# A change to a kernel

A Trainium2 kernel in raw Bass. Each change is traced through the code before it is run; then its result is given, and at the end why.

## The inputs

From the reference program:

~~~python
D_MODEL = 1024
BATCH = 1
SEQ = 1024
DEPTH = 2
SSM_HEADS = 16
SSM_HEAD_DIM = 64
SSM_INNER = SSM_HEADS * SSM_HEAD_DIM
SSM_GROUPS = 2
SSM_STATE = 128
SSM_CONV = 5
SSM_CHUNK = 128
SSM_XBC = SSM_INNER + 2 * SSM_GROUPS * SSM_STATE
POOL_WIDTH = D_MODEL
POOL_WINDOWS = (2, 4, 8, 16)
POOL_GROUP = POOL_WIDTH // len(POOL_WINDOWS)
EVEN_IN = SSM_INNER + SSM_XBC + 2 * SSM_HEADS + POOL_WIDTH
EVEN_MIX = SSM_INNER + POOL_WIDTH
ATT_HEADS = 8
ATT_HEAD_DIM = 64
ATT_BLOCK = 128
REL_BUCKETS = 32
REL_MAX_DIST = 128
FF = 2816
FF_CONV = 3
EPS = 1e-6
N_EVEN = (DEPTH + 1) // 2
N_ODD = DEPTH // 2
kernel_name = 'hybrid_ssd_pool_diffattn_encoder'
~~~

The reference program's inputs, by name, type and shape:

~~~text
x: float32 [1, 1024, 1024]
c: float32 [1, 1024]
norm_g: float32 [2, 4, 1024]
w_ada: float32 [2, 1024, 6144]
b_ada: float32 [2, 6144]
e_w_in: float32 [1, 1024, 3616]
e_conv_w: float32 [1, 5, 1536]
e_conv_b: float32 [1, 1536]
e_dt_bias: float32 [1, 2, 16]
e_a_log: float32 [1, 2, 16]
e_d_skip: float32 [1, 16]
e_ssm_norm: float32 [1, 1024]
e_pool_w: float32 [1, 4, 256, 256]
e_pool_scale: float32 [1, 1024]
e_w_out: float32 [1, 2048, 1024]
o_w_qkv: float32 [1, 1024, 3072]
o_lam_q1: float32 [1, 64]
o_lam_k1: float32 [1, 64]
o_lam_q2: float32 [1, 64]
o_lam_k2: float32 [1, 64]
o_subln: float32 [1, 128]
o_w_o: float32 [1, 1024, 1024]
rel_table: float32 [32, 8]
f_w_up: float32 [2, 1024, 5632]
f_conv_w: float32 [2, 3, 2816]
f_conv_b: float32 [2, 2816]
f_w_down: float32 [2, 2816, 1024]
~~~

## The kernel

This version passes the check below. Parts that the changes do not touch are left out, as marked.

~~~python
from contextlib import ExitStack, contextmanager
import numpy as np
import concourse.bass as bass
from concourse import mybir
P = 128
SEQ = 1024
D = 1024
KT = D // P
CH = SEQ // P
HALF = 512
SSM_HEADS, SSM_HEAD_DIM, SSM_GROUPS, SSM_STATE = 16, 64, 2, 128
HPG = SSM_HEADS // SSM_GROUPS
# ... lines 13 to 15 left out
FF = 2816
# ... lines 17 to 26 left out
ds = bass.ds
P_BADA, P_C, P_SSMN, P_PSC, P_SUBLN = 0, 96, 104, 112, 120
P_NG, P_CW = 0, 64
P_FCW, P_FCB, P_CB = 0, 66, 110
U_DT, U_U, U_XS, U_Z = 0, 1, 9, 21
U_OUTB, U_OUTA = 29, 37
# ... lines 33 to 40 stand in the diff
    def at(self, back=0):
        v = (self.n - back) * self.unit
        return v if self.i is None else v + self.i * (self.per * self.unit)
# ... lines 44 to 47 left out
def loop(eng, count, ticks=()):
    starts = []
    with eng.Fori(0, count) as i:
        for t, per in ticks:
# ... lines 52 to 54 left out
    for (t, per), s in zip(ticks, starts):
        assert t.n - s == per, (t.sem, t.n - s, per)
        t.n, t.i = s + per * count, None
def build(nc, io, out, stop="end", dbg=None):
    ctx = ExitStack()
    with ctx:
        base = (nc.sbuf_base + 31) // 32 * 32
        KB = 1024
        def at(name, kb, shape, dt=F32):
            return nc.alloc_sbuf_tensor_at(name, shape, dt, offset=base + int(kb * KB))
        def sem(name):
            return ctx.enter_context(nc.semaphore(name))
        X = at("x_res", 0, [P, KT, SEQ])
        Hh = at("h_hi", 32, [P, KT, SEQ], F32R)
        Hl = at("h_lo", 64, [P, KT, SEQ], F32R)
# ... lines 70 to 72 left out
        AR = 120
        sq = at("sq", AR, [P, 2, SEQ])
# ... lines 75 to 84 stand in the diff
        UPW = 1040
        up = at("pool_in", AR, [P, 2, UPW])
# ... lines 87 to 92 left out
        MS = AR + 82
        ident = at("ident", MS, [P, P])
        ones = at("ones", MS + 0.5, [P, P])
        par = at("params", MS + 1, [P, 4, P])
        mods = at("mods", MS + 3, [P, 96])
        coef = at("coef", MS + 3.375, [P, 8, 8])
        cs_c = at("silu_c", MS + 3.625, [P, 8])
        std = at("std", MS + 3.6875, [P, 8])
        rs = at("rstd", MS + 3.75, [P, 8])
# ... lines 102 to 107 stand in the diff
        def scratch(name, shape):
            return nc.dram_tensor(name, shape, F32, kind="Internal").ap()
        z_dram = scratch("z_scratch", [KT, P, SEQ])
        yp_dram = scratch("yp_scratch", [KT, P, SEQ])
# ... lines 112 to 114 left out
        f_dram = scratch("bias_scratch", [ATT_HEADS, 2048])
        skew_dram = scratch("skew_scratch", [ATT_HEADS, P, STRIP])
# ... lines 117 to 128 stand in the diff
        s_small = sem("dve_small_done")
        s_pconst = sem("pool_const_loaded")
# ... lines 131 to 133 left out
        s_yps = [sem("yp_saved0"), sem("yp_saved1")]
        s_dts = sem("dt_saved")
# ... lines 136 to 142 stand in the diff
            s, nk = u0 % 2, src.shape[1]
            if u0 >= 2:
                sp.wait_ge(s_lo, u0 - 1 + 2 * i)
            sp.dma_start(w_raw[:, s, :].rearrange("p (k c) -> p k c", k=nk), src).then_inc(s_loaded[s], 16)
        def split_hi(act, u0, i=0):
            s = u0 % 2
            act.wait_ge(s_loaded[s], 16 * (u0 // 2 + 1) + 16 * i)
            if u0 >= 2:
                act.wait_ge(s_used, u0 - 1 + 2 * i)
            act.activation(w_hi[:, s], w_raw[:, s], ACT.Copy).then_inc(s_hi, 1)
        def split_lo(dve, u0, i=0):
            s = u0 % 2
            dve.wait_ge(s_hi, u0 + 1 + 2 * i)
            dve.tensor_tensor(w_lo[:, s], w_raw[:, s], w_hi[:, s].bitcast(F32), ALU.subtract).then_inc(s_lo, 1)
        def gemm_tile(pe, u0, ps, nk=KT, cw=P, m=0, rh=None, rl=None, k_wait=None):
            s = u0 % 2
            for k in range(nk):
                if k_wait:
                    k_wait(k)
                wh = w_hi[:, s, k * cw + m * P:k * cw + m * P + P]
                wl = w_lo[:, s, k * cw + m * P:k * cw + m * P + P]
                for n in range(2):
                    o, c = ps[:, n * HALF:(n + 1) * HALF], slice(n * HALF, (n + 1) * HALF)
                    pe.matmul(o, wh, rh[:, k, c], start=(k == 0), stop=False)
                    pe.matmul(o, wh, rl[:, k, c], start=False, stop=False)
                for n in range(2):
                    o, c = ps[:, n * HALF:(n + 1) * HALF], slice(n * HALF, (n + 1) * HALF)
                    last = pe.matmul(o, wl, rh[:, k, c], start=False, stop=(k == nk - 1))
            return last
        phases = {}
        def barrier(eng, who):
            phases[who] = phases.get(who, 0) + 1
            eng.drain().then_inc(s_phase, 1)
            eng.wait_ge(s_phase, 4 * phases[who])
# ... lines 177 to 187 stand in the diff
            act.activation(std[:, 0:8], pM[:, 1, 0:8], ACT.Sqrt, bias=eps[:, 0:1], scale=1.0 / D).then_inc(s_std, 1)
        def stats_pe(pe):
            a, r, = tick("pe", s_sq), tick("pe", s_rs)
            for k in range(KT):
# ... lines 192 to 197 left out
            for c in range(CH):
                last = pe.matmul(pM[:, 0, c * P:(c + 1) * P], rs[:, c:c + 1].to_broadcast([P, P]), ident[:],
                                 start=True, stop=True)
            last.then_inc(s_R, 1)
        def stats_dve(dve):
# ... lines 203 to 210 stand in the diff
                if k < KT:
                    if k >= 2:
                        dve.wait_ge(s_t2, u.at() + k - 1)
                    dve.tensor_tensor(t1[:, k % 2], src[:, k], pM[:, 0], ALU.mult).then_inc(s_t1, 1)
                if k >= 1:
                    dve.wait_ge(s_nh, h.next())
                    dve.tensor_tensor(Hl[:, k - 1], t2[:, (k - 1) % 2], Hh[:, k - 1].bitcast(F32), ALU.subtract).then_inc(s_nl, 1)
            u.next(KT)
            t.next(KT)
        def norm_pool(pool, a, b):
            t, l = tick("pool", s_t1), tick("pool", s_nl)
            for k in range(KT):
                pool.wait_ge(s_t1, t.next())
                if k >= 2:
# ... lines 225 to 232 stand in the diff
                act.activation(Hh[:, k], t2[:, k % 2], ACT.Copy).then_inc(s_nh, 1)
        def residual_dve(dve, g):
# ... lines 235 to 237 left out
            for k in range(KT + 1):
                if k < KT:
                    dve.tensor_tensor(t1[:, k % 2], O[:, k], pM[:, 0], ALU.mult).then_inc(s_t1, 1)
                if k >= 1:
                    dve.wait_ge(s_t1, t.next())
                    dve.scalar_tensor_tensor(X[:, k - 1], t1[:, (k - 1) % 2], g(k - 1), X[:, k - 1],
                                             ALU.mult, ALU.add).then_inc(s_res, 1)
# ... lines 245 to 247 left out
        def residual(who, eng, g):
            if who == "act":
                stats_act(eng, O)
            elif who == "pe":
                stats_pe(eng)
            elif who == "dve":
                residual_dve(eng, g)
# ... lines 255 to 267 stand in the diff
        def a_of(n):
# ... lines 269 to 297 stand in the diff
            if u < U_U:
                return 1024 + SSM_XBC + 32 - P
            if u < U_XS:
                return 1024 + SSM_XBC + 32 + (u - U_U) * P
# ... lines 302 to 307 stand in the diff
            def prow(tile, r0, ap):
                nonlocal n_par
                sp.dma_start(rows[r0:r0 + ap.shape[0], tile, :], ap).then_inc(s_par, 16)
# ... lines 311 to 317 left out
            prow(1, P_CW, io["e_conv_w"][0].rearrange("j (r c) -> (j r) c", c=P))
            prow(2, P_FCW, io["f_conv_w"][0].rearrange("j (r c) -> (j r) c", c=P))
            prow(2, P_FCB, io["f_conv_b"].rearrange("l (r c) -> (l r) c", c=P))
# ... lines 321 to 334 stand in the diff
            load_unit(sp, 2, 0, unit_src(w_in, 0, 8, in_cols(2), P))
# ... lines 336 to 342 stand in the diff
            def pairs(u0, n, src):
                with sp.Fori(0, n // 2) as i:
# ... lines 345 to 361 left out
            with sp.Fori(0, 4) as i:
                for hh in range(2):
                    for j in range(3):
                        u = U_ATT + 3 * hh + j
                        s = u % 2
                        sp.wait_ge(s_lo, u - 1 + 6 * i)
                        sp.dma_start(w_raw[:, s, :].rearrange("p (k c) -> p k c", k=8),
                                     unit_src(wq, 0, 8, (i * 2 + (hh + 8 * (1, 0, 2)[j])) * P, P)).then_inc(s_loaded[s], 16)
# ... lines 370 to 373 left out
        def ffn_stream(sp, layer, u0):
            wu, wd = io["f_w_up"][layer], io["f_w_down"][layer]
            with sp.Fori(0, 5) as i:
                for j in range(12):
                    u = u0 + j
                    s = u % 2
                    sp.wait_ge(s_lo, u - 1 + 12 * i)
                    if j < 8:
                        src = unit_src(wu, 0, 8, (j % 2) * FF + (j // 2) * P + i * 512, P)
                    else:
                        src = unit_src(wd, i * 4, 4, (j - 8) * 256, 256)
# ... lines 385 to 390 left out
        def setup_pool(pool):
            pool.memset(ident[:], 0.0).then_inc(s_ident, 1)
            pool.memset(ones[:], 1.0).then_inc(s_ones, 1)
            pool.memset(eps[:], EPS).then_inc(s_ones, 1)
            for n, first in enumerate((s_gev, s_vev, s_dev[0], s_dev[1])):
                pool.memset(credit[:, n:n + 1], 0.0).then_inc(first, 1)
# ... lines 397 to 402 stand in the diff
            pe.wait_ge(s_ones, 2)
            pe.wait_ge(s_par, 16 * 11)
# ... lines 405 to 420 stand in the diff
        def setup_dve(dve):
            dve.wait_ge(s_parT, 1)
            for t in range(4):
                dve.tensor_copy(par[:, t, 0:PR[t]], pM[:, 0, t * P:t * P + PR[t]]).then_inc(s_parC, 1)
# ... lines 425 to 431 stand in the diff
            scale_coef(dve, 0, 0)
        def scale_coef(dve, layer, half):
            m = mods[:, layer * 48 + half * 24 + 8:layer * 48 + half * 24 + 16]
            g = par[:, 1, P_NG + layer * 32 + half * 16:P_NG + layer * 32 + half * 16 + 8]
            dve.scalar_tensor_tensor(coef[:, layer * 4 + half * 2], m, 1.0, g, ALU.add, ALU.mult).then_inc(s_small, 1)
        def gate_coef(dve, layer, half):
            m = mods[:, layer * 48 + half * 24 + 16:layer * 48 + half * 24 + 24]
            g = par[:, 1, P_NG + layer * 32 + half * 16 + 8:P_NG + layer * 32 + half * 16 + 16]
            dve.tensor_tensor(coef[:, layer * 4 + half * 2 + 1], m, g, ALU.mult).then_inc(s_small, 1)
        def ev_in_wait(pe, q, i=0):
# ... lines 442 to 451 stand in the diff
                    for n in range(2):
# ... lines 453 to 455 left out
                        for k in range(2):
                            last = pe.matmul(pM[:, (q % 3) // 2, (q % 3) % 2 * HALF:(q % 3) % 2 * HALF + HALF],
# ... lines 458 to 485 stand in the diff
            def yp_evac(q):
# ... lines 487 to 490 left out
                act.activation(ca[:, m, n * HALF:(n + 1) * HALF],
                               pM[:, (q % 3) // 2, (q % 3) % 2 * HALF:(q % 3) % 2 * HALF + HALF], ACT.Copy,
                               scale=par[:, 0, P_PSC + 2 * g + m:P_PSC + 2 * g + m + 1]).then_inc(s_ype, 1)
            act.wait_ge(s_init, 4)
            for j in range(8):
                u = U_U + j
                act.wait_ge(s_used, u + 1)
                if j >= 2:
                    act.wait_ge(s_pg, j - 1)
                act.activation(up[:, j % 2, 8:8 + SEQ], pG[:, u % 2], ACT.Copy).then_inc(s_evin[u % 2], 1)
# ... lines 501 to 506 left out
            with act.Fori(0, 6) as i:
                for s in range(2):
                    u = U_XS + s
                    act.wait_ge(s_used, u + 1 + 2 * i)
                    act.activation(cp[:, s, 2:2 + SEQ], pG[:, u % 2], ACT.Copy).then_inc(s_evin[u % 2], 1)
                    split_hi(act, u + 2, i)
                    act.wait_ge(s_conv, s + 1 + 2 * i)
                    act.activation(xbc[:, ds(2 * i + s, 1), :], ca[:, s:s + 1, :], ACT.Silu).then_inc(s_silu, 1)
            act.wait_ge(s_conv, 12)
            for j in range(8):
                u = U_Z + j
                s = j % 2
                act.wait_ge(s_used, u + 1)
# ... lines 520 to 523 left out
        def inproj_dve(dve):
            for s in range(2):
                dve.memset(up[:, s, 0:8], 0.0).then_inc(s_init, 1)
                dve.memset(up[:, s, 8 + SEQ:UPW], 0.0).then_inc(s_init, 1)
# ... lines 528 to 535 stand in the diff
            for j in range(8):
                u, s, g = U_U + j, j % 2, j // 2
# ... lines 538 to 540 left out
                dve.tensor_tensor(w[:, s, 8:16], w[:, s, 8:16], edge[:, g, 0:8], ALU.mult).then_inc(s_edge, 1)
# ... lines 542 to 546 left out
                    dve.wait_ge(s_ypm, 4 * g)
# ... lines 548 to 553 stand in the diff
            with loop(dve, 6, ((ch, 8),)) as i:
                for s in range(2):
                    u = U_XS + s
                    dve.wait_ge(s_evin[u % 2], u // 2 + 1 + i)
                    for k in range(5):
# ... lines 559 to 563 left out
                        else:
                            dve.wait_ge(s_cch, ch.next())
                            dve.scalar_tensor_tensor(o, x_, w, o, ALU.mult, ALU.add
                                                     ).then_inc(s_cch if k < 4 else s_conv, 1)
# ... lines 568 to 574 stand in the diff
                for h in range(2):
# ... lines 576 to 578 left out
        def inproj_pool(pool):
# ... lines 580 to 583 left out
            for j in range(8):
# ... lines 585 to 588 left out
                for lv, (src, dst, off, lo, hi) in enumerate(((up, ta, None, 1, 1040), (ta, tb, 1, 2, 1039),
# ... lines 590 to 594 left out
                    pool.tensor_tensor(dst[:, s, lo:hi], src[:, s, l:l + n], src[:, s, r:r + n], ALU.add
                                       ).then_inc(s_win, 1)
                    adds += 1
# ... lines 598 to 603 stand in the diff
                pool.dma_start(z_dram[j], cp[:, j % 2, 0:SEQ]).then_inc(s_zs[j % 2], 16)
# ... lines 605 to 615 left out
        def split_O_act(act, n, loaded):
            act.wait_ge(s_ypl, 16 * (n + 1))
            for k in range(KT):
                act.activation(Hh[:, k], O[:, k], ACT.Copy).then_inc(s_oh, 1)
        def split_O_dve(dve, n):
            for k in range(KT):
                dve.wait_ge(s_oh, KT * n + k + 1)
                dve.tensor_tensor(Hl[:, k], O[:, k], Hh[:, k].bitcast(F32), ALU.subtract).then_inc(s_ol, 1)
        def gemm8_pe(pe, u0, ev, k_wait=None):
            def body(i, s):
                pe.wait_ge(s_lo, u0 + s + 1 + 2 * i)
                gemm_tile(pe, u0 + s, pG[:, s], rh=Hh, rl=Hl, k_wait=k_wait if i is first else None
                          ).then_inc(s_used, 1)
# ... lines 629 to 665 left out
        T2 = at("cs_rows", AR + 68, [64, SEQ], F32R)
        NT2 = at("neg_cs_rows", AR + 72, [64, SEQ], F32R)
# ... lines 668 to 672 left out
        alog = at("a_log", AR + 76.75, [P, 32])
# ... lines 674 to 687 left out
        st = at("state", AR + 16, [P, 2, 1024])
# ... lines 689 to 698 stand in the diff
                                                  [sem("st0"), sem("st1")], [sem("off0"), sem("off1")],
# ... lines 700 to 705 left out
        def ssd1_pool(pool):
            pool.dma_start(dtT[:], dt_dram).then_inc(s_sdl, 16)
            pool.dma_start(dskip[:], io["e_d_skip"].to_broadcast([P, 16])).then_inc(s_sdl, 16)
            pool.dma_start(dtb[:], io["e_dt_bias"].rearrange("a b c -> a (b c)").to_broadcast([P, 32])).then_inc(s_sdl, 16)
            pool.dma_start(alog[:], io["e_a_log"].rearrange("a b c -> a (b c)").to_broadcast([P, 32])).then_inc(s_sdl, 16)
# ... lines 711 to 758 left out
        def ssd1_act(act):
# ... lines 760 to 762 left out
            for g in range(2):
                act.wait_ge(s_g, g + 1)
                act.activation(Gm[:, g], pM[:, g], ACT.Copy).then_inc(s_gc, 1)
        def ssd1_dve(dve):
# ... lines 767 to 770 left out
            for h in range(2):
                dve.tensor_copy(BS[:, 4 * h:4 * h + 4].rearrange("p c n -> p (c n)"), pM[:, h]).then_inc(s_bc, 1)
        def ssd2_dve(dve):
            n = [0]
            def then(ins):
                ins.then_inc(s_sp, 1)
                n[0] += 1
                dve.wait_ge(s_sp, n[0])
# ... lines 779 to 783 left out
            dve.wait_ge(s_spe, 1)
# ... lines 785 to 788 left out
            then(dve.tensor_scalar(p, z2, 1.0 / 15, None, ALU.mult))
            for k in (13, 11, 9, 7, 5, 3):
                then(dve.scalar_tensor_tensor(p, p, 1.0 / k, z2, ALU.add, ALU.mult))
# ... lines 792 to 798 stand in the diff
            dve.wait_ge(s_cs2, 1)
            f, b = slice(0, 16), slice(16, 32)
            cf = pM[:, 0, 0:128].rearrange("p (c h) -> p c h", c=CH)
            cb = pM[:, 0, 128:256].rearrange("p (c h) -> p c h", c=CH)
            dve.tensor_copy(csS[:, :, f], cf).then_inc(s_csc, 1)
            dve.tensor_copy(csS[:, :, b], cb).then_inc(s_csc, 1)
            dve.tensor_copy(totS[:].rearrange("p c h -> p (c h)"), pM[:, 0, 512:768]).then_inc(s_csc, 1)
            dve.wait_ge(s_csc, 3)
            dve.tensor_copy(arg[:, 0, :, f], csS[:, :, f]).then_inc(s_csc, 1)
            dve.tensor_tensor(arg[:, 0, :, b], totS[:, :, b], csS[:, :, b], ALU.subtract).then_inc(s_csc, 1)
            dve.tensor_tensor(arg[:, 1, :, f], totS[:, :, f], csS[:, :, f], ALU.subtract).then_inc(s_csc, 1)
            dve.tensor_copy(arg[:, 1, :, b], csS[:, :, b]).then_inc(s_csc, 1)
            dve.wait_ge(s_ex, 3)
            dve.tensor_tensor(wS[:], w0[:], dtS[:], ALU.mult).then_inc(s_csc, 1)
            dve.wait_ge(s_T2h, 1)
            dve.tensor_tensor(T2[32:64, :], pG[0:32, 1], T2[0:32, :].bitcast(F32), ALU.subtract).then_inc(s_T2l, 1)
# ... lines 815 to 829 stand in the diff
                pe.matmul(pM[:, 0, d * P:(d + 1) * P], tri[:, d], aS[:, :, d * 16:(d + 1) * 16], start=True, stop=True)
            pe.matmul(pM[:, 0, 512:768], ones[:], aS[:], start=True, stop=True).then_inc(s_cs2, 1)
# ... lines 832 to 838 stand in the diff
                    pe.wait_ge(s_yev, h - 3)
# ... lines 840 to 1102 left out
        onehot = at("onehot", AR + 44, [32, 2048])
        relt = at("rel_table", AR + 52, [32, ATT_HEADS])
# ... lines 1105 to 1111 stand in the diff
                                                    sem("probs_done"), sem("sums_inverted"), sem("att1"), sem("att2"))
        s_aT, s_aTh, s_aTl, s_av = sem("att_transposed"), sem("att_T_hi_done"), sem("att_T_lo_done"), sem("av_done")
# ... lines 1114 to 1116 left out
        def attprep_pool(pool):
            for n, nm in enumerate(("o_lam_q1", "o_lam_k1", "o_lam_q2", "o_lam_k2")):
                pool.dma_start(lamv[0:64, n:n + 1], io[nm].rearrange("a (d o) -> (a d) o", o=1)).then_inc(s_atl, 16)
            pool.dma_start(onehot[:], io["bucket_onehot"]).then_inc(s_atl, 16)
            pool.dma_start(relt[:], io["rel_table"]).then_inc(s_atl, 16)
# ... lines 1122 to 1127 left out
        def attprep_dve(dve):
            dve.memset(v_t[:], 0.0).then_inc(s_vz, 1)
            dve.wait_ge(s_atl, 96)
# ... lines 1131 to 1137 stand in the diff
            dve.scalar_tensor_tensor(nlam[:, 0:1], nlam[:, 2:3], -LAM_INIT, nlam[:, 1:2], ALU.add, ALU.subtract
                                     ).then_inc(s_lam, 1)
            dve.tensor_scalar(nlam[:, 4:5], par[:, 0, P_SUBLN:P_SUBLN + 1], 1.0 - LAM_INIT, None, ALU.mult
# ... lines 1141 to 1152 stand in the diff
        def att_pe(pe, hh, i):
# ... lines 1154 to 1359 left out
        def wo_dve(dve):
# ... lines 1361 to 1366 left out
            for j in range(8):
                dve.wait_ge(s_used, U_WO + j + 1)
# ... lines 1369 to 1373 left out
        s_xo, s_xoc, s_out = sem("out_transposed"), sem("out_copied"), sem("out_saved")
# ... lines 1375 to 1381 left out
        def out_act(act):
            for c in range(CH):
                act.wait_ge(s_xo, c + 1)
                act.activation(ost[:, c], pG[:, c % 2], ACT.Copy).then_inc(s_xoc, 1)
        def out_pool(pool):
            for c in range(CH):
                pool.wait_ge(s_xoc, c + 1)
                pool.dma_start(out[0, c * P:(c + 1) * P, :], ost[:, c]).then_inc(s_out, 16)
            pool.wait_ge(s_out, 16 * CH)
        dumps = {"setup": X, "norm": Hh, "inproj": xbc, "mix0": O, "gate": O, "res0": X, "ffn0": X, "att": v_t, "wo": O}
        def program(who, e):
            def do(fs):
                if fs.get(who):
# ... lines 1395 to 1403 stand in the diff
                yield "inproj"
                do(dict(pool=outb_pool, pe=outb_pe, act=outb_act, dve=outb_dve))
                barrier(e, who)
                do(dict(pool=ssd1_pool, pe=ssd1_pe, act=ssd1_act, dve=ssd1_dve))
                barrier(e, who)
                do(dict(pe=ssd2_pe, act=ssd2_act, dve=ssd2_dve))
                barrier(e, who)
                do(dict(pool=diag_pool, pe=diag_pe, act=diag_act, dve=diag_dve))
                barrier(e, who)
                do(dict(pool=off_pool, pe=off_pe, dve=off_dve))
                barrier(e, who)
                do(dict(pool=gate_pool, pe=gate_pe, dve=gate_dve))
                barrier(e, who)
# ... lines 1417 to 1419 left out
                barrier(e, who)
# ... lines 1421 to 1426 left out
                barrier(e, who)
# ... lines 1428 to 1431 left out
                barrier(e, who)
# ... lines 1433 to 1438 left out
                barrier(e, who)
                do(dict(pool=wo_pool, pe=wo_pe, act=wo_act, dve=wo_dve))
                barrier(e, who)
# ... lines 1442 to 1446 left out
                barrier(e, who)
# ... lines 1448 to 1452 left out
                    break
# ... lines 1454 to 1461 stand in the diff
        @block.tensor
# ... lines 1463 to 1490 left out
def kernel(**inputs):
# ... lines 1492 to 1494 left out
    arrays, io = {}, {}
    for name, a in [(n, inputs[n]) for n in _INS] + list(shape_tables().items()):
        a = np.ascontiguousarray(a)
        arrays[f"in_{name}"] = a
        io[name] = nc.dram_tensor(f"in_{name}", a.shape, mybir.dt.from_np(a.dtype), kind="ExternalInput").ap()
# ... lines 1500 to 1503 left out
~~~

## The check

Each version is built for the chip and then run in the instruction-level simulator with its race detector on. The run must end, and the outputs must be finite and agree with the reference within bounds. A version can fail by a data race, a semaphore race, a deadlock, NaN or inf, wrong values, a read of memory that it has not written, or a refusal by the build. The simulator fills memory that was never written with NaN and refuses most reads of bytes that still belong to an earlier tile.

## Change 1, to the kernel above

~~~diff
--- before.py
+++ after.py
@@ -33,8 +33,7 @@
 U_FFN0, U_ATT, U_WO, U_FFN1 = 45, 111, 135, 143
 U_END = 209
 UNITS_FFN = 66
-ADA_START = 8
-ADA_AFTER = {0: 0, **{1 + j: n for j, n in enumerate((2, 2, 2, 2, 1, 1, 1, 1))}}
+ADA_START, ADA_U, ADA_XS, ADA_Z, ADA_END = 8, 8, 16, 40, 48
 class Tick:
     def __init__(self, sem, unit=1):
         self.sem, self.unit, self.n, self.i, self.per = sem, unit, 0, None, 0
@@ -75,10 +74,11 @@
         t1 = at("norm_t1", AR + 8, [P, 2, SEQ])
         t2 = at("norm_t2", AR + 16, [P, 2, SEQ])
         O = at("mix_out", AR + 49, [P, KT, SEQ])
-        xin = at("x_in", AR, [P, CH, D])
+        xin = at("x_in", AR + 34, [P, CH, D])
         rows = at("param_rows", AR + 32, [P, 4, P])
         xbc = at("xbc_T", AR, [P, 12, SEQ])
         ada_w = at("ada_w", AR + 48, [P, 2, 8, 256])
+        ada_w0 = at("ada_w_first", 32, [P, ADA_START // 2, 8, 512])
         CPW = 1028
         cp = at("conv_in", AR + 64, [P, 2, CPW])
         ca = at("conv_acc", AR + 72.25, [P, 2, SEQ])
@@ -102,6 +102,7 @@
         eps = at("eps", MS + 3.8125, [P, 8])
         lamv = at("lam_v", MS + 3.875, [P, 8])
         credit = at("credit", MS + 4, [P, 8])
+        ada_r = [at("ada_part0", AR + 80.25, [P, 256]), at("ada_part1", MS + 4.25, [P, 256])]
         nlam = at("neg_lam", MS + 3.9375, [P, 8])
         pG = ctx.enter_context(nc.psum_tensor("psum_gemm", [P, 2, 1024], F32))
         pM = ctx.enter_context(nc.psum_tensor("psum_misc", [P, 2, 1024], F32))
@@ -117,12 +118,16 @@
         s_phase = sem("phase_done")
         s_loaded = [sem("w_loaded0"), sem("w_loaded1")]
         s_hi, s_lo, s_used = sem("w_hi_done"), sem("w_lo_done"), sem("w_used")
-        s_par, s_xin = sem("params_loaded"), sem("x_loaded")
+        s_par, s_xin = sem("params_loaded"), [sem("x_loaded0"), sem("x_loaded1")]
         s_ident, s_ones = sem("ident_done"), sem("ones_done")
         s_parT, s_parC = sem("params_transposed"), sem("params_copied")
         s_cs = sem("silu_c_done")
         s_xT, s_xC = sem("x_transposed"), sem("x_copied")
-        s_adaL, s_adaU, s_mods = [sem("ada_loaded0"), sem("ada_loaded1")], sem("ada_used"), sem("mods_done")
+        s_adaF = [sem(f"ada_first_loaded{n}") for n in range(4)]
+        s_adaL, s_mods = [sem("ada_loaded0"), sem("ada_loaded1")], sem("mods_done")
+        s_adaP, s_adaV, s_apc, s_avc = (sem("ada_batch_pool"), sem("ada_batch_dve"), sem("ada_step_pool"),
+                                        sem("ada_step_dve"))
+        s_red = sem("ada_part_summed")
         s_sq, s_squ, s_std, s_rs, s_R = sem("squared"), sem("square_used"), sem("std_done"), sem("rstd_done"), sem("rstd_rows")
         s_t1, s_t2, s_nh, s_nl = sem("norm_t1_done"), sem("norm_t2_done"), sem("norm_hi_done"), sem("norm_lo_done")
         s_res = sem("residual_done")
@@ -136,7 +141,6 @@
         s_cch, s_conv, s_silu = sem("conv_step"), sem("conv_done"), sem("silu_done")
         s_zs = [sem("z_saved0"), sem("z_saved1")]
         s_init = sem("pads_zeroed")
-        s_dbg = sem("dbg")
         def unit_src(w, kt0, nk, c0, cw):
             return w.rearrange("(k p) n -> p k n", p=P)[:, ds(kt0, nk), ds(c0, cw)]
         def load_unit(sp, u0, i, src):
@@ -177,11 +181,13 @@
         tk = {}
         def tick(who, s):
             return tk.setdefault((who, s.name), Tick(s))
-        def stats_act(act, src):
+        def stats_act(act, src, ready=None):
             a, b, c = tick("act", s_sq), tick("act", s_squ), tick("act", s_R)
             for k in range(KT):
                 if k >= 2:
                     act.wait_ge(s_squ, b.at() + k - 1)
+                if ready:
+                    ready(k)
                 act.activation(sq[:, k % 2], src[:, k], ACT.Square).then_inc(s_sq, 1)
             b.next(KT)
             act.wait_ge(s_squ, b.at())
@@ -203,8 +209,10 @@
             t = tick("dve", s_std)
             dve.wait_ge(s_std, t.next())
             dve.reciprocal(rs[:, 0:8], std[:, 0:8]).then_inc(s_rs, 1)
-        def norm_dve(dve, src):
+        def norm_dve(dve, src, between=None):
             stats_dve(dve)
+            if between:
+                between(dve)
             r, t, h, u = tick("dve", s_R), tick("dve", s_t1), tick("dve", s_nh), tick("dve", s_t2)
             dve.wait_ge(s_R, r.next())
             for k in range(KT + 1):
@@ -225,8 +233,10 @@
                     pool.wait_ge(s_nl, l.at() + k - 1)
                 pool.tensor_scalar(t2[:, k % 2], t1[:, k % 2], a(k), b(k), ALU.mult, ALU.add).then_inc(s_t2, 1)
             l.next(KT)
-        def norm_act(act, src):
-            stats_act(act, src)
+        def norm_act(act, src, ready=None, between=None):
+            stats_act(act, src, ready)
+            if between:
+                between(act)
             t = tick("act", s_t2)
             for k in range(KT):
                 act.wait_ge(s_t2, t.next())
@@ -255,13 +265,18 @@
             else:
                 residual_pool(eng)
             barrier(eng, who)
-        def norm(who, eng, src, a, b):
+        def norm(who, eng, src, a, b, ready=None, between=None):
             if who == "act":
-                norm_act(eng, src)
+                norm_act(eng, src, ready, between)
             elif who == "pe":
                 stats_pe(eng)
+                if between:
+                    between(eng)
             elif who == "dve":
-                norm_dve(eng, src)
+                norm_dve(eng, src, between)
+                if ready:
+                    for u in range(2):
+                        split_lo(eng, u)
             else:
                 norm_pool(eng, a, b)
             barrier(eng, who)
@@ -269,29 +284,61 @@
             return lambda k: coef[:, n, k:k + 1]
         def mod_of(layer, which):
             return lambda k: mods[:, layer * 48 + which * 8 + k:layer * 48 + which * 8 + k + 1]
-        def ada_plan():
-            b, plan = ADA_START, {}
-            for u in range(U_U, U_OUTB):
-                n = ADA_AFTER.get(u, 1 if u < U_Z else 2)
-                plan[u] = list(range(b, b + n))
-                b += n
-            assert b == 48, b
-            return plan
-        plan = ada_plan()
+        def ada_owner(b):
+            if b < ADA_START:
+                return (s_adaP, s_adaV)[b % 2], b // 2 + 1
+            if b < ADA_XS:
+                return s_adaV, 4 + b - ADA_U + 1
+            if b < ADA_Z:
+                return s_adaP, 4 + b - ADA_XS + 1
+            return s_adaV, 12 + b - ADA_Z + 1
+        def ada_src(eng, b, i=0, per=0):
+            if b < ADA_START:
+                eng.wait_ge(s_adaF[b // 2], 16)
+                return ada_w0[:, b // 2, :, (b % 2) * 256:(b % 2) * 256 + 256]
+            eng.wait_ge(s_adaL[b % 2], 16 * ((b - ADA_START) // 2 + 1) + 8 * per * i)
+            return ada_w[:, b % 2]
+        def ada_dve(dve, b):
+            w = ada_src(dve, b)
+            n = 7 * (ada_owner(b)[1] - 1)
+            for k in range(KT):
+                c = cs_c[:, k:k + 1]
+                if k:
+                    dve.wait_ge(s_avc, n + k)
+                if k == KT - 1 and b >= 2:
+                    dve.wait_ge(s_red, b - 1)
+                if k == 0:
+                    dve.tensor_scalar(w[:, 0], w[:, 0], c, None, ALU.mult).then_inc(s_avc, 1)
+                elif k < KT - 1:
+                    dve.scalar_tensor_tensor(w[:, 0], w[:, k], c, w[:, 0], ALU.mult, ALU.add).then_inc(s_avc, 1)
+                else:
+                    dve.scalar_tensor_tensor(ada_r[b % 2][:], w[:, k], c, w[:, 0], ALU.mult, ALU.add).then_inc(s_adaV, 1)
+        def ada_pool(pool, b, i=0, per=0):
+            w = ada_src(pool, b, i, per)
+            n = 3 * (ada_owner(b)[1] - 1) + 3 * per * i
+            c = cs_c[:].rearrange("p (k o) -> p k o", o=1).to_broadcast([P, KT, 256])
+            pool.tensor_tensor(w, w, c, ALU.mult).then_inc(s_apc, 1)
+            pool.wait_ge(s_apc, n + 1)
+            pool.tensor_tensor(w[:, 0:4], w[:, 0:4], w[:, 4:8], ALU.add).then_inc(s_apc, 1)
+            pool.wait_ge(s_apc, n + 2)
+            pool.tensor_tensor(w[:, 0:2], w[:, 0:2], w[:, 2:4], ALU.add).then_inc(s_apc, 1)
+            pool.wait_ge(s_apc, n + 3)
+            if b >= 2:
+                pool.wait_ge(s_red, b - 1 + per * i)
+            pool.tensor_tensor(ada_r[b % 2][:], w[:, 0], w[:, 1], ALU.add).then_inc(s_adaP, 1)
         def ada_pe(pe, b, i=0, per=0):
-            s = b % 2
-            pe.wait_ge(s_adaL[s], 16 * (b // 2 + 1) + 16 * (per // 2) * i)
+            owner, n = ada_owner(b)
+            pe.wait_ge(owner, n + per * i)
             for m in range(2):
-                for k in range(KT):
-                    last = pe.matmul(pM[:, 1, ds(512 + 2 * b + m + per * 2 * i, 1)], ada_w[:, s, k, m * P:(m + 1) * P],
-                                     cs_c[:, k:k + 1], start=(k == 0), stop=(k == KT - 1))
-            last.then_inc(s_adaU, 1)
-        def ada_load(sp, b):
-            s = b % 2
-            if b >= 2:
-                sp.wait_ge(s_adaU, b - 1)
+                last = pe.matmul(pM[:, 1, ds(512 + 2 * b + m + per * 2 * i, 1)], ada_r[b % 2][:, m * P:(m + 1) * P],
+                                 ones[:, 0:1], start=True, stop=True)
+            last.then_inc(s_red, 1)
+        def ada_load(sp, b, i=0, per=0):
+            if b >= ADA_START + 2:
+                owner, n = ada_owner(b - 2)
+                sp.wait_ge(owner, n + per * i)
             l, c = divmod(b * 256, 6 * D)
-            sp.dma_start(ada_w[:, s], unit_src(io["w_ada"][l], 0, 8, c, 256)).then_inc(s_adaL[s], 16)
+            sp.dma_start(ada_w[:, b % 2], unit_src(io["w_ada"][l], 0, 8, c, 256)).then_inc(s_adaL[b % 2], 16)
         w_in = io["e_w_in"][0]
         w_out = io["e_w_out"][0]
         def in_cols(u):
@@ -302,6 +349,14 @@
             if u < U_Z:
                 return 1024 + (u - U_XS) * P
             return (u - U_Z) * P
+        def ada_of(u):
+            if u < U_U:
+                return []
+            if u < U_XS:
+                return [ADA_U + u - U_U]
+            if u < U_Z:
+                return [ADA_XS + 2 * (u - U_XS), ADA_XS + 2 * (u - U_XS) + 1]
+            return [ADA_Z + u - U_Z]
         block = ctx.enter_context(nc.Block())
         def sp_program(sp):
             n_par = 0
@@ -321,14 +376,17 @@
             prow(2, P_CB, io["e_conv_b"].rearrange("a (r c) -> (a r) c", c=P))
             prow(3, P_FCW, io["f_conv_w"][1].rearrange("j (r c) -> (j r) c", c=P))
             assert n_par == 11
-            sp.dma_start(xin[:], io["x"][0].rearrange("(c p) d -> p c d", p=P)).then_inc(s_xin, 16)
-            for b in range(ADA_START):
-                ada_load(sp, b)
+            for n in range(2):
+                sp.dma_start(xin[:, :, n * HALF:(n + 1) * HALF],
+                             io["x"][0].rearrange("(c p) d -> p c d", p=P)[:, :, n * HALF:(n + 1) * HALF]
+                             ).then_inc(s_xin[n], 16)
+            for n in range(ADA_START // 2):
+                sp.dma_start(ada_w0[:, n], unit_src(io["w_ada"][0], 0, 8, n * 512, 512)).then_inc(s_adaF[n], 16)
+            for u in range(2):
+                load_unit(sp, u, 0, unit_src(w_in, 0, 8, in_cols(u), P))
             if stop in ("setup", "norm"):
                 return
-            for u in range(2):
-                load_unit(sp, u, 0, unit_src(w_in, 0, 8, in_cols(u), P))
-            sp.wait_ge(s_phase, 4)
+            sp.wait_ge(s_xC, KT)
             sp.dma_start(pool_w[:], io["e_pool_w"][0].rearrange("g (k p) d -> p (g k) d", p=P)).then_inc(s_pconst, 16)
             sp.dma_start(edge[:], io["pool_edge"].rearrange("(o g) e -> o g e", o=1).to_broadcast([P, 4, 16])
                          ).then_inc(s_pconst, 16)
@@ -336,7 +394,7 @@
             for u in range(0, U_OUTB):
                 if 3 <= u + 3 < U_OUTB:
                     load_unit(sp, u + 3, 0, unit_src(w_in, 0, 8, in_cols(u + 3), P))
-                for b in plan.get(u, []):
+                for b in ada_of(u):
                     ada_load(sp, b)
             stream_rest(sp)
         def stream_rest(sp):
@@ -397,6 +455,10 @@
             pool.wait_ge(s_ident, 1)
             pool.affine_select(out=ident[:], in_=ident[:], compare_op=ALU.not_equal, fill=1.0, base=0,
                                pattern=[[-1, P]], channel_multiplier=1).then_inc(s_ident, 1)
+            pool.wait_ge(s_cs, 1)
+            for b in range(0, ADA_START, 2):
+                ada_pool(pool, b)
+            pool.wait_ge(s_small, 1)
         PR = (121, 124, 122, 66)
         def setup_pe(pe):
             pe.wait_ge(s_ident, 2)
@@ -405,16 +467,14 @@
             for t in range(4):
                 last = pe.transpose(pM[:, 0, t * P:t * P + PR[t]], rows[0:PR[t], t, :], ident[0:PR[t], 0:PR[t]])
             last.then_inc(s_parT, 1)
-            pe.wait_ge(s_xin, 16)
             for j in range(KT):
+                if j % 4 == 0:
+                    pe.wait_ge(s_xin[j // 4], 16)
                 if j >= 2:
                     pe.wait_ge(s_xC, j - 1)
                 for c in range(CH):
                     last = pe.transpose(pG[:, j % 2, c * P:(c + 1) * P], xin[:, c, j * P:(j + 1) * P], ident[:])
                 last.then_inc(s_xT, 1)
-            pe.wait_ge(s_cs, 1)
-            for b in range(ADA_START):
-                ada_pe(pe, b)
         def setup_act(act):
             act.wait_ge(s_parC, 4)
             act.activation(cs_c[:], par[:, 0, P_C:P_C + 8], ACT.Silu).then_inc(s_cs, 1)
@@ -425,7 +485,17 @@
             for j in range(KT):
                 dve.wait_ge(s_xT, j + 1)
                 dve.tensor_copy(X[:, j], pG[:, j % 2]).then_inc(s_xC, 1)
-            dve.wait_ge(s_adaU, ADA_START)
+        def ada_first_pe(pe):
+            for b in range(ADA_START):
+                ada_pe(pe, b)
+        def first_split_act(act):
+            split_hi(act, 0)
+            split_hi(act, 1)
+        def first_mods_dve(dve):
+            dve.wait_ge(s_cs, 1)
+            for b in range(1, ADA_START, 2):
+                ada_dve(dve, b)
+            dve.wait_ge(s_red, ADA_START)
             dve.wait_ge(s_parC, 4)
             dve.tensor_tensor(mods[:, 0:16], pM[:, 1, 512:528], par[:, 0, 0:16], ALU.add).then_inc(s_mods, 1)
             dve.wait_ge(s_mods, 1)
@@ -442,10 +512,10 @@
             if q >= 2:
                 pe.wait_ge(s_evin[q % 2], q // 2 + i)
         def inproj_pe(pe):
-            def unit(u, i=0):
+            def unit(u, i=0, hook=None):
                 pe.wait_ge(s_lo, u + 1 + 2 * i)
                 ev_in_wait(pe, u, i)
-                gemm_tile(pe, u, pG[:, u % 2], rh=Hh, rl=Hl).then_inc(s_used, 1)
+                gemm_tile(pe, u, pG[:, u % 2], rh=Hh, rl=Hl, k_wait=hook).then_inc(s_used, 1)
             def pool_product(g):
                 pe.wait_ge(s_pg, 2 * (g + 1))
                 for m in range(2):
@@ -458,28 +528,27 @@
                                              pool_w[:, 2 * g + k, m * P:(m + 1) * P],
                                              pg[:, k, n * HALF:(n + 1) * HALF], start=(k == 0), stop=(k == 1))
                         last.then_inc(s_ypm, 1)
-            pe.wait_ge(s_pconst, 32)
             for u in range(0, U_XS):
                 unit(u)
-                for b in plan.get(u, []):
+                for b in ada_of(u):
                     ada_pe(pe, b)
+                if u == 3:
+                    pe.wait_ge(s_pconst, 32)
                 if u >= 3 and u % 2 == 1:
                     pool_product((u - 3) // 2)
             pool_product(3)
-            b0 = plan[U_XS][0]
             with pe.Fori(0, 6) as i:
                 for s in range(2):
-                    unit(U_XS + s, i)
-                    ada_pe(pe, b0 + s, i, 2)
-            b0 = plan[U_Z][0]
+                    def hook(k):
+                        if k == 4:
+                            ada_pe(pe, ADA_XS + 2 * s, i, 4)
+                    unit(U_XS + s, i, hook)
+                    ada_pe(pe, ADA_XS + 2 * s + 1, i, 4)
             with pe.Fori(0, 4) as i:
                 for s in range(2):
                     unit(U_Z + s, i)
-                    for bb in range(2):
-                        ada_pe(pe, b0 + 2 * s + bb, i, 4)
+                    ada_pe(pe, ADA_Z + s, i, 2)
         def inproj_act(act):
-            split_hi(act, 0)
-            split_hi(act, 1)
             act.wait_ge(s_used, 1)
             act.activation(dt_row[96:128, :], pG[96:128, 0, :], ACT.Copy).then_inc(s_evin[0], 1)
             split_hi(act, 2)
@@ -528,8 +597,7 @@
                 dve.memset(cp[:, s, 0:2], 0.0).then_inc(s_init, 1)
                 dve.memset(cp[:, s, 2 + SEQ:CPW], 0.0).then_inc(s_init, 1)
             dve.wait_ge(s_init, 8)
-            for u in range(3):
-                split_lo(dve, u)
+            split_lo(dve, 2)
             dve.wait_ge(s_pconst, 32)
             e = 0
             adds = 0
@@ -548,6 +616,7 @@
                 dve.scalar_tensor_tensor(pg[:, s], w[:, s, 8:8 + SEQ], 1.0 / POOL_WINDOWS[g],
                                          up[:, s, 8:8 + SEQ], ALU.mult, ALU.subtract).then_inc(s_pg, 1)
                 split_lo(dve, u + 2)
+                ada_dve(dve, ADA_U + j)
             dve.wait_ge(s_yps[0], 64)
             dve.wait_ge(s_yps[1], 64)
             ch = Tick(s_cch)
@@ -568,7 +637,8 @@
                     split_lo(dve, u + 2, i)
             for j in range(8):
                 split_lo(dve, U_Z + j + 2)
-            dve.wait_ge(s_adaU, 48)
+                ada_dve(dve, ADA_Z + j)
+            dve.wait_ge(s_red, ADA_END)
             dve.tensor_tensor(mods[:, 16:96], pM[:, 1, 528:608], par[:, 0, 16:96], ALU.add).then_inc(s_mods, 1)
             dve.wait_ge(s_mods, 2)
             for l in range(2):
@@ -598,6 +668,9 @@
                 if u >= 3 and u % 2 == 1:
                     yp_save(pool, (u - 3) // 2)
             yp_save(pool, 3)
+            with pool.Fori(0, 12) as i:
+                for s in range(2):
+                    ada_pool(pool, ADA_XS + s, i, 2)
             for j in range(8):
                 u = U_Z + j
                 pool.wait_ge(s_evin[u % 2], u // 2 + 1)
@@ -689,10 +762,10 @@
         s_sdl, s_sc = sem("ssd_loaded"), sem("ssd_consts")
         s_xst, s_xsc = [sem("xs_T0"), sem("xs_T1")], [sem("xs_copied0"), sem("xs_copied1")]
         s_bt, s_bc, s_g, s_gc = sem("B_transposed"), sem("B_copied"), sem("G_done"), sem("G_copied")
-        s_dtt, s_sp, s_spe, s_na, s_cs2, s_csc = (sem("dt_transposed"), sem("softplus_steps"), sem("softplus_exp"),
-                                                  sem("A_done"), sem("cumsum_done"), sem("cumsum_copied"))
-        s_ex, s_csT, s_T2h, s_T2l, s_NT = (sem("decays_exp"), sem("cs_transposed"), sem("cs_rows_hi"),
-                                           sem("cs_rows_lo"), sem("neg_cs_done"))
+        s_dtt, s_sp, s_spe, s_cs2, s_csc = (sem("dt_transposed"), sem("softplus_steps"), sem("softplus_exp"),
+                                                  sem("cumsum_done"), sem("cumsum_copied"))
+        s_ex, s_T2h, s_T2l = (sem("decays_exp"), sem("cs_rows_hi"),
+                                           sem("cs_rows_lo"))
         s_dif, s_exp, s_M, s_xd, s_y, s_yev = ([sem("diff0"), sem("diff1")], sem("exp_done"), sem("M_done"),
                                                sem("xd_done"), sem("y_done"), sem("y_evacuated"))
         s_xw, s_Sp, s_st, s_off, s_tmp, s_yacc = ([sem("xw0"), sem("xw1")], [sem("S0"), sem("S1")],
@@ -792,7 +865,7 @@
             then(dve.scalar_tensor_tensor(p, p, 1.0, z, ALU.add, ALU.mult))
             then(dve.tensor_scalar(r, v, 0.0, None, ALU.max))
             then(dve.scalar_tensor_tensor(dtS[:].rearrange("p c h -> p (c h)"), p, 2.0, r, ALU.mult, ALU.add))
-            dve.wait_ge(s_na, 1)
+            dve.wait_ge(s_spe, 2)
             na = alog[:].rearrange("p (o h) -> p o h", o=1).to_broadcast([P, CH, 32])
             then(dve.scalar_tensor_tensor(aS[:], dtS[:], -1.0, na, ALU.mult, ALU.mult))
             assert n[0] == 17, n
@@ -815,15 +888,15 @@
         def ssd2_act(act):
             act.wait_ge(s_sp, 2)
             act.activation(sp_[:, 2], sp_[:, 1], ACT.Exp, scale=-1.0).then_inc(s_spe, 1)
-            act.activation(alog[:], alog[:], ACT.Exp).then_inc(s_na, 1)
+            act.activation(alog[:], alog[:], ACT.Exp).then_inc(s_spe, 1)
             act.wait_ge(s_csc, 7)
             act.activation(offE[:], arg[:, 0], ACT.Exp).then_inc(s_ex, 1)
             act.activation(w0[:], arg[:, 1], ACT.Exp).then_inc(s_ex, 1)
             act.activation(dec[:], totS[:], ACT.Exp).then_inc(s_ex, 1)
-            act.wait_ge(s_csT, 1)
+            act.wait_ge(s_cs2, 2)
             act.activation(T2[0:32, :], pG[0:32, 1], ACT.Copy).then_inc(s_T2h, 1)
             act.wait_ge(s_T2l, 1)
-            act.activation(NT2[:], T2[:].bitcast(F32), ACT.Copy, scale=-1.0).then_inc(s_NT, 1)
+            act.activation(NT2[:], T2[:].bitcast(F32), ACT.Copy, scale=-1.0).then_inc(s_T2h, 1)
         def ssd2_pe(pe):
             pe.wait_ge(s_sp, 17)
             for d in range(2):
@@ -832,7 +905,7 @@
             pe.wait_ge(s_csc, 2)
             for c in range(CH):
                 last = pe.transpose(pG[0:32, 1, c * P:(c + 1) * P], csS[:, c], ident[:])
-            last.then_inc(s_csT, 1)
+            last.then_inc(s_cs2, 1)
         def diag_pe(pe):
             def y_of(h):
                 if h >= 4:
@@ -1105,7 +1178,7 @@
         frow = at("bias_rows", AR + 53, [ATT_HEADS, 2048])
         s_atl, s_lam, s_f, s_fc, s_fs, s_strip = (sem("att_tables_loaded"), sem("lambda_steps"), sem("bias_rows_done"),
                                                   sem("bias_rows_copied"), sem("bias_saved"), sem("strip_loaded"))
-        s_lps, s_lexp = sem("lambda_sums"), sem("lambda_exp")
+        s_lexp = sem("lambda_exp")
         s_qh, s_ql, s_vt, s_vT, s_vh, s_vl = (sem("qk_hi"), sem("qk_lo"), sem("v_copied"), sem("v_transposed"),
                                               sem("v_hi_done"), sem("v_lo_done"))
         s_qk, s_add, s_nm, s_pe, s_r, s_a1, s_a2 = (sem("scores_done"), sem("bias_added"), sem("max_negated"),
@@ -1131,7 +1204,7 @@
             lv = lamv[0:64, 0:4].rearrange("p (a b) -> p a b", b=2)
             dve.tensor_tensor(lamv[0:64, 4:6], lv[:, :, 0], lv[:, :, 1], ALU.mult).then_inc(s_lam, 1)
             for n in range(4):
-                dve.wait_ge(s_f, n + 1)
+                dve.wait_ge(s_f, n + 2)
                 dve.tensor_copy(frow[:, n * HALF:(n + 1) * HALF], pG[0:8, n // 2, (n % 2) * HALF:(n % 2) * HALF + HALF]
                                 ).then_inc(s_fc, 1)
             dve.wait_ge(s_lexp, 1)
@@ -1141,12 +1214,12 @@
                               ).then_inc(s_lam, 1)
         def attprep_pe(pe):
             pe.wait_ge(s_lam, 1)
-            pe.matmul(pM[:, 0, 0:2], ones[0:64, :], lamv[0:64, 4:6], start=True, stop=True).then_inc(s_lps, 1)
+            pe.matmul(pM[:, 0, 0:2], ones[0:64, :], lamv[0:64, 4:6], start=True, stop=True).then_inc(s_f, 1)
             for n in range(4):
                 pe.matmul(pG[0:8, n // 2, (n % 2) * HALF:(n % 2) * HALF + HALF], relt[:], onehot[:, n * HALF:(n + 1) * HALF],
                           start=True, stop=True).then_inc(s_f, 1)
         def attprep_act(act):
-            act.wait_ge(s_lps, 1)
+            act.wait_ge(s_f, 1)
             act.activation(nlam[:, 1:3], pM[:, 0, 0:2], ACT.Exp).then_inc(s_lexp, 1)
         def att_vals(hh, i):
             return lambda per, k: per * hh + k + i * (2 * per)
@@ -1395,9 +1468,8 @@
                     fs[who](e)
             def seq():
                 do(dict(pool=setup_pool, pe=setup_pe, act=setup_act, dve=setup_dve))
-                barrier(e, who)
-                yield "setup"
-                norm(who, e, X, a_of(0), mod_of(0, 0))
+                norm(who, e, X, a_of(0), mod_of(0, 0), lambda k: e.wait_ge(s_xC, k + 1),
+                     dict(pool=None, pe=ada_first_pe, act=first_split_act, dve=first_mods_dve)[who])
                 yield "norm"
                 do(dict(pool=inproj_pool, pe=inproj_pe, act=inproj_act, dve=inproj_dve))
                 barrier(e, who)
@@ -1454,8 +1526,8 @@
             if stop != "end" and who == "pool":
                 t = dumps[stop]
                 src = t[:, 0:KT] if t.dtype == F32 else t[:, 0:KT].bitcast(F32)
-                e.dma_start(out[0].rearrange("(p k) s -> p k s", p=P), src).then_inc(s_dbg, 16)
-                e.wait_ge(s_dbg, 16)
+                e.dma_start(out[0].rearrange("(p k) s -> p k s", p=P), src).then_inc(s_out, 16)
+                e.wait_ge(s_out, 16)
         @block.sync
         def _(sp):
             sp_program(sp)
~~~

### Trace

1. The diff, in order.
   - Constants: `ADA_AFTER` is replaced by the ranges 8, 16, 40, 48.
   - SBUF: `xin` moves to AR+34..66. New `ada_w0` covers 32..96 (over `Hh` and `Hl`), and `ada_r` sits at AR+80.25 and MS+4.25.
   - Semaphores: `s_xin` is split in two; `s_adaF`, `s_adaP`, `s_adaV`, `s_apc`, `s_avc`, `s_red` are new; `s_adaU` and `s_dbg` go.
   - `stats_act`, `norm_act`, `norm_dve` and `norm` gain `ready` or `between` hooks, or both.
   - `ada_plan` becomes `ada_owner` plus DVE and Pool reductions. `ada_pe` now only sums partitions into pM[:,1,512+2b].
   - SP loads x in halves, four first ada batches, and units 0 and 1. `s_phase` 4 becomes `s_xC` 8.
   - setup and the first norm lose the barrier between them.
   - inproj: PE, DVE and Pool take ada work per unit.
   - The ssd2 and attprep semaphores are merged, and the dump uses `s_out`.

2. Space. `xin` is 8*1024*4 = 32 KiB, AR+34..66, clear of `rows` (AR+32..34) and `sq`, `t1`, `t2` (AR..24). `ada_w0` is 4*8*512*4 = 64 KiB. The second `ada_r` ends at MS+5.25 = 207.25 KiB = 212224 bytes above `base`. The Trainium skill gives about 208 KiB usable, 212992 bytes, so 768 bytes remain for `base`, whose value is not printed. No printed line exceeds the limit.

3. Does `ada_w0` get overwritten by `Hh` or `Hl` while it is being read? `Hh` follows `s_t2` on ACT. Pool writes `t2` only after `pool.wait_ge(s_small, 1)`. That increment comes from `scale_coef`, after `dve.wait_ge(s_red, ADA_START)`, so all eight batches have been reduced. `Hl` follows `s_nh`. Ordered.

4. With the first barrier gone, what orders X, `eps`, `par` and pM? ACT squares X[:,k] after `s_xC` k+1. The later DVE reads of X follow `s_std`, which ACT reaches only after its last `s_xC` wait. `eps` reaches ACT through PE's `s_ones` 2, then `s_parT`, then `s_parC` 4. The rows of rstd overwrite pM[:,0] after `s_rs`, itself downstream of ACT's `s_parC` 4. ada columns lie in pM bank 3, while the stats use pM[:,1,0:8] in bank 2. `coef` and `mods` reach Pool through `s_small`. Each gap is covered by a chain of waits.

5. The first eight batches. Pool reduces b=0, giving `s_adaP` 1; DVE reduces b=1, giving `s_adaV` 1. PE waits for them in turn, raising `s_red` to 1 and 2. b=2 writes `ada_r[0]` after `s_red` >= 1, and b=3 writes `ada_r[1]` after >= 2. `s_avc` makes 7 steps per batch and `s_apc` 3, matching `7 * (ada_owner(b)[1] - 1)` and the factor 3. b=7 is `s_adaV` 4. No cycle among these.

6. Steady-state numbers. b=8 is `s_adaV` 5 and b=15 is 12. b=16 is `s_adaP` 5, and b=39 is 28. b=40 is `s_adaV` 13, b=47 is 20. `s_adaL` for b=8 is 16 in slot 0. In the Pool loop per=2 adds 16 per trip, as do the loads. SP's wait before b=10 is `s_adaV` 5. Counts agree. The `xin` bytes under `ada_w` are released by `s_xC` 8 before any `ada_load`.

7. Can the new waits in the pooling part of inproj form a ring? PE's loop body is now:
   `unit(u)`, then `for b in ada_of(u): ada_pe(pe, b)`, then `if u >= 3 and u % 2 == 1: pool_product((u - 3) // 2)`.
   - u=0: no ada.
   - u=1: unit 1, then b=8, waiting for `s_adaV` >= 5.
   - u=2: unit 2, then b=9, waiting for >= 6.
   - u=3: unit 3, then b=10. `ada_owner(10)` gives 4 + 10 - 8 + 1 = 7. Only after that does PE issue `pool_product(0)`.

8. The DVE side has u = 1 + j. Each trip writes `pg[:, s]` with `.then_inc(s_pg, 1)`, then `split_lo(dve, u + 2)`, then `ada_dve(dve, ADA_U + j)`.
   - j=0: pg[:,0], `s_pg` 1, then b=8, `s_adaV` 5. It needs unit 1 evacuated and the ada load that SP issues at u=1. PE passes u=1.
   - j=1: pg[:,1], `s_pg` 2, then b=9, `s_adaV` 6. PE passes u=2.
   - j=2: g=1, s=0. Before the write to pg[:,0] stands `dve.wait_ge(s_ypm, 4 * g)`, here `s_ypm` >= 4. Its `if` is in the left-out lines just above.

9. Must that wait apply at j=2? `pool_product(0)` reads `pg[:, k]` for k=0 and 1, the same two slots each group uses, and increments `s_ypm` once per (m, n): 2*2 = 4 per group. The value 4*g is therefore exactly the completion of groups 0..g-1. j=2 is the first trip that overwrites a slot of group 0, and g=1 gives 4. A condition that skipped j=2 would leave pg[:,0] unprotected in the starting version, which passes with the race detector on. So the wait holds at j=2.

10. Joining the two: PE at u=3 waits for `s_adaV` >= 7. Only `ada_dve(10)`, at the end of DVE trip j=2, brings it from 6 to 7. DVE in trip j=2 waits for `s_ypm` >= 4, whose increments come from `pool_product(0)`, queued on PE behind the `s_adaV` wait. Each engine's queue executes its waits in program order, and no other engine raises either semaphore here: Pool owns b=16 onward through `s_adaP`. Neither can move, on any schedule. In the earlier code `ada_pe` waited only for a DMA through `s_adaL`, so PE reached the product without DVE trip j=2.

11. The remaining places. In the XS loop PE waits for Pool batches with the hook at k=4, but it is not reached. ssd2: `s_spe` 2 and `s_cs2` 2 each keep one producing engine. attprep: the lambda matmul takes `s_f` 1, so the four bias waits shift to n+2, matching 2..5. The dump through `s_out` belongs to debug stops only.

12. Weighing: the space margin cannot be formed fully, and nothing printed breaks it. The PE/DVE ring at u=3, j=2 is certain and needs no particular timing. The forecast is that the run should stop in inproj with PE waiting for `s_adaV` 7 and DVE for `s_ypm` 4.

Verdict before the run: it deadlocks (chance of passing: 4 in 100).

### Result

The version deadlocked.

~~~text
DeadlockException: Deadlock detected!
simulate(): machine quiescent with 26 timeline(s) still parked — deadlock:
  core 0 I-1086: parked on SemWait { wait: SyncWait { sync_type: semaphore, id: 124, ant_name: Some("ada_batch_dve"), wait_mode: sem_ge_imm, wait_value: Some(7), wait_reg: None }, receive_overhead_ns: 29 }
  core 0 I-11190: parked on SemWait { wait: SyncWait { sync_type: semaphore, id: 147, ant_name: Some("yp_evacuated"), wait_mode: sem_ge_imm, wait_value: Some(2), wait_reg: None }, receive_overhead_ns: 8 }
  core 0 I-180: parked on SemWait { wait: SyncWait { sync_type: semaphore, id: 104, ant_name: Some("w_lo_done"), wait_mode: sem_ge_imm, wait_value: Some(6), wait_reg: None }, receive_overhead_ns: 0 }
  core 0 I-7400: parked on SemWait { wait: SyncWait { sync_type: semaphore, id: 146, ant_name: Some("yp_product"), wait_mode: sem_ge_imm, wait_value: Some(1), wait_reg: None }, receive_overhead_ns: 8 }
  core 0 I-8757: parked on SemWait { wait: SyncWait { sync_type: semaphore, id: 146, ant_name: Some("yp_product"), wait_mode: sem_ge_imm, wait_value: Some(4), wait_reg: None }, receive_overhead_ns: 7 }
[cut]
~~~

## Trying a fix

Step 10 found this ring. The message matches it: I-1086 is PE waiting for `ada_batch_dve` 7 at u=3, and I-8757 is DVE waiting for `yp_product` 4 at j=2. PE must issue the pool product before the batch wait at every odd u.

~~~diff
--- before.py
+++ after.py
@@ -531,10 +531,10 @@
             for u in range(0, U_XS):
                 unit(u)
-                for b in ada_of(u):
-                    ada_pe(pe, b)
                 if u == 3:
                     pe.wait_ge(s_pconst, 32)
                 if u >= 3 and u % 2 == 1:
                     pool_product((u - 3) // 2)
+                for b in ada_of(u):
+                    ada_pe(pe, b)
             pool_product(3)
             with pe.Fori(0, 6) as i:
~~~

At u=3 the product needs only `s_pg` 2, from trips j=0 and j=1. It frees DVE trip j=2, which then raises `s_adaV` to 7. At u=5 and u=7 the product frees j=4 and j=6 likewise. Batch b needs `s_red` b-1, which PE raised one unit earlier. Batch columns and product slots stay in different banks. The XS and Z loops count through, so the main risk is a second fault in unprinted lines. Chance of passing: 83 in 100.

The patched version passed the check.

The run confirms the new order through to the end (not run on a chip). The patch cures the fault and keeps the change; PE gives up summing batches 10, 12 and 14 ahead of products 0 to 2.

"at every odd u": u=1 has no product. "one unit earlier": for b=10 to 15, `ada_pe` of batch b-2 comes two units before that of b, and for b=8 and 9 it lies in the first norm. "needs only `s_pg` 2" rests on left-out lines, which likely also wait for evacuations.

## Why change 1 failed

The fault is a cycle of waits in in-order streams. The rule: an instruction must not stand behind a wait that cannot be met, directly or through other engines, until that same instruction has run. It follows from the code and the message. Before the change the batch wait hung on a load, and that load only on earlier batches and earlier weight splits, so either order of batch and product was safe.

The Trainium skill on debugging hangs lists an unsatisfiable set of semaphore waits as a cause, so a chip would hang too (not run).

The trace in hindsight. Steps 7 to 10 decided it. Step 9 inferred that the wait applies at j=2 from left-out lines; the result settles that doubt.

Step 1 says "four first ada batches": the four DMAs of 512 columns carry eight batches of 256. Step 10 says "Pool owns b=16 onward through `s_adaP`": Pool owns 16 to 39, and 40 to 47 belong to DVE through `s_adaV`, as step 6 has it. Neither touches the ring.

Step 2's tight space also closes, since the version was built and ran, and the patched version passed with the same layout.

To carry over. When an engine gains a wait on another engine's work, check whether that work, or anything queued before it, waits directly or through other engines for an instruction that the first engine issues after the new wait. In a loop, trace the first trip that reuses a buffer slot as well.
